# A change to a kernel

A Trainium2 kernel in Tile. Each change is traced through the code before it is run; then its result is given, and at the end why.

## The inputs

From the reference program:

~~~python
D_MODEL = 1024
BATCH = 1
SEQ = 256
DEPTH = 2
CHUNK = 64
Q_BLOCK = 128
RMS_EPS = 1e-6
D_FF = 2816
POOL_WINDOWS = (2, 4, 8, 16)
POOL_GROUP = D_MODEL // 8
POOL_WIDTH = POOL_GROUP * len(POOL_WINDOWS)
FOX_HEADS = 8
FOX_HEAD_DIM = D_MODEL // (2 * FOX_HEADS)
FOX_WIDTH = FOX_HEADS * FOX_HEAD_DIM
AB_IN = POOL_WIDTH + 3 * FOX_WIDTH + FOX_HEADS
AB_MIX = POOL_WIDTH + FOX_WIDTH
MLA_HEADS = 16
MLA_NOPE = 64
MLA_ROPE = 32
MLA_V = 64
MLA_Q_LORA = 256
MLA_KV_LORA = 128
MLA_IN = MLA_Q_LORA + MLA_KV_LORA + MLA_ROPE
ROPE_THETA = 10000.0
N_EVEN = (DEPTH + 1) // 2
N_ODD = DEPTH // 2
N_A_LAYERS = DEPTH // 2
N_B_LAYERS = DEPTH - N_A_LAYERS
EPS = 1e-6
NEG = -1e30
M_HEADS = 8
M_DV = D_MODEL // M_HEADS
M_DQK = M_DV // 2
M_CHUNK = 64
N_QH = 16
N_KVH = 4
HEAD_DIM = 64
CMP_BLOCK = 32
CMP_STRIDE = 16
CMP_HIDDEN = 256
SEL_BLOCK = 64
SEL_TOPK = 16
WINDOW = 512
Q_BLOCK_2 = 64
FORCE_SCORE = 1e4
_drawn_inputs = setup_inputs
def setup_inputs(seed=0):
    out = dict(first_inputs(seed))
    for name, value in second_inputs(seed + 1).items():
        if name != "x":
            out[name + "_2"] = value
    return out
def setup_inputs(seed=0):
    import zlib
    import numpy as np
    out = dict(_drawn_inputs(seed))
    spreads = {}
    factors = {'mla_q_norm': 6.131,
     'mla_kv_norm': 4.02,
     'ffn_norm_2': 3.245,
     'a_g_head_2': 5.45,
     'kv_norm_2': 8.0,
     'cmp_pe_2': 8.0,
     'k_norm_2': 8.0,
     'b_q_norm_2': 8.0}
    for name, (base, spread) in spreads.items():
        noise = np.random.default_rng([zlib.crc32(name.encode()), seed]).standard_normal(out[name].shape)
        drawn = base * np.exp(spread * noise) if base else spread * noise
        out[name] = __import__('jax').numpy.asarray(drawn.astype(out[name].dtype))
    for name, factor in factors.items():
        out[name] = (out[name] * factor).astype(out[name].dtype)
    return out
~~~

## The kernel

This version passes the check below. Parts that the changes do not touch are left out, as marked.

~~~python
from contextlib import ExitStack
import numpy as np
import concourse.bass as bass
import concourse.tile as tile
from concourse import mybir
from concourse._compat import with_exitstack
F32 = mybir.dt.float32
F32R = mybir.dt.float32r
BF = mybir.dt.bfloat16
I32 = mybir.dt.int32
AF = mybir.ActivationFunctionType
ALU = mybir.AluOpType
AX = mybir.AxisListType
PSUM = bass.MemoryType.PSUM
P = 128
T = 256
D = 1024
DFF = 2816
UNIT = 1024
NRAW = 4
NSPL = 8
EPS = 1e-6
NEG = -1e30
# ... lines 24 to 30 stand in the diff
def _constants():
    c = np.zeros((P, C_N), np.float32)
    p = np.arange(P)
    c[:, C_ID:C_ID + P] = np.eye(P)
    c[:, C_TRI:C_TRI + P] = p[:, None] <= p[None, :]
    c[:, C_ONE:C_ONE + P] = 1.0
    c[:, C_MC:C_MC + P] = np.where(p[None, :] > p[:, None], NEG, 0.0)
    c[:, C_MT:C_MT + P] = np.where(p[:, None] > p[None, :], NEG, 0.0)
    c[:, C_MM:C_MM + P] = np.where(p[None, :] // 64 > p[:, None] // 64, NEG, 0.0)
    for t in range(2):
        j = np.arange(16)
        ok = (j[None, :] < 15) & (16 * j[None, :] + 31 <= t * P + p[:, None])
        c[:, C_CMP + 16 * t:C_CMP + 16 * t + 16] = np.where(ok, 0.0, NEG)
    for h in range(8):
        c[[h, 32 + h, 64 + h], C_SEL + h] = 1.0
    c[:, C_V31] = p >= 31
    frq = (10000.0 ** (-np.arange(0, 32, 2) / 32)).astype(np.float32)
# ... lines 48 to 53 stand in the diff
        self.hi, self.lo, self.k0, self.n = hi, lo, k0, n
    def at(self, k, a, b):
        o = (k - self.k0) * self.n
        return self.hi[:, o + a:o + b], self.lo[:, o + a:o + b]
class K:
    def __init__(self, tc, ctx):
        self.tc, self.nc, self.ctx = tc, tc.nc, ctx
        e = ctx.enter_context
        self.cst = e(tc.tile_pool(name="cst", bufs=1))
        self.raw = e(tc.tile_pool(name="raw", bufs=NRAW))
        self.spl = e(tc.tile_pool(name="spl", bufs=NSPL))
        self.xt = e(tc.tile_pool(name="xt", bufs=2))
        self.tmp = e(tc.tile_pool(name="tmp", bufs=2))
        self.mm = e(tc.tile_pool(name="mm", bufs=6, space=PSUM))
        self.tr = e(tc.tile_pool(name="tr", bufs=2, space=PSUM))
        self.plan, self.made = [], []
        self.used = self.freed = 0
    def mat(self, w, c0, c1, k0, k1):
        n = c1 - c0
        if (k1 - k0) * n > UNIT:
            for k in range(k0, k1, UNIT // n):
                self.mat(w, c0, c1, k, k + UNIT // n)
            return
        src = w[k0 * P:k1 * P, c0:c1].rearrange("(c p) n -> p c n", p=P)
        self.plan.append(((k1 - k0) * n, k0, n, [(lambda r: r.rearrange("p (c n) -> p c n", n=n), src)], None))
    def pump(self, n=NSPL):
        nc = self.nc
        while len(self.made) < len(self.plan) and len(self.made) < self.freed + n:
            size, k0, n, srcs, cuts = self.plan[len(self.made)]
            raw = self.raw.tile([P, UNIT], F32, name="raw")
            for view, ap in srcs:
                nc.sync.dma_start(view(raw[:, :size]), ap)
            hi = self.spl.tile([P, UNIT], F32R, name="whi")
            lo = self.spl.tile([P, UNIT], F32R, name="wlo")
            for dst, src in cuts or [(lambda a: a, lambda a: a)]:
                h, l, r = dst(hi[:, :size]), dst(lo[:, :size]), src(raw[:, :size])
                nc.scalar.copy(h, r)
                nc.vector.tensor_sub(l, r, h.bitcast(F32))
            self.made.append(Unit(hi, lo, k0, n))
    def take(self):
        self.pump()
        self.used += 1
        return self.made[self.used - 1]
    def free(self, n=None):
        self.freed = self.used if n is None else self.freed + n
        self.pump()
    def mm3(self, out, x, w, start, stop):
        mm = self.nc.tensor.matmul
        (xh, xl), (wh, wl) = x, w
        mm(out, xh, wh, start=start, stop=False)
        mm(out, xh, wl, start=False, stop=False)
        mm(out, xl, wh, start=False, stop=stop)
    def ws3(self, out, w, x, start, stop):
        mm = self.nc.tensor.matmul
        (xh, xl), (wh, wl) = x, w
        mm(out, wh, xh, start=start, stop=False)
        mm(out, wh, xl, start=False, stop=False)
        mm(out, wl, xh, start=False, stop=stop)
    def pair(self):
        return self.xt.tile([P, 8, T], F32R, name="xh"), self.xt.tile([P, 8, T], F32R, name="xl")
    def bank(self):
        return self.mm.tile([P, 512], F32, name="bank")
    def tbank(self):
        return self.tr.tile([P, 512], F32, name="tbank")
    def rsqrt(self, out, x, n, scale=1.0, eps=0.0, v=None):
        shape = [P, *n] if isinstance(n, tuple) else [P, n]
        u, a, y = (self.tmp.tile(shape, F32, name=f"rs{c}{'x'.join(map(str, shape[1:]))}") for c in "uay")
        v = v or self.nc.gpsimd
        v.tensor_scalar(u, x, 0.5 * scale, 0.5 * eps, op0=ALU.mult, op1=ALU.add)
        v.tensor_scalar(y.bitcast(I32), u.bitcast(I32), -0.5, float(0x5ef759df - 2 ** 31), op0=ALU.mult, op1=ALU.add)
        for it in range(3):
            o = y if it < 2 else out
            if n == 1:
                v.tensor_scalar(a, y, y, u, op0=ALU.mult, op1=ALU.mult)
                v.tensor_scalar(o, a, -1.5, y, op0=ALU.add, op1=ALU.mult)
                continue
            v.tensor_mul(a, y, y)
            v.tensor_mul(a, a, u)
            v.tensor_scalar(a, a, -1.5, None, op0=ALU.add)
            v.tensor_mul(o, a, y)
    def split(self, hi, lo, src):
        self.nc.scalar.copy(hi, src)
        self.nc.vector.tensor_sub(lo, src, hi.bitcast(F32))
    def rms(self, rs, src, n, gain=None):
        nc = self.nc
        junk = self.tmp.tile([P, D], BF, name="junk", bufs=1)
        nc.scalar.activation(junk[:, :n], src, AF.Square, accum_out=rs)
        self.rsqrt(rs, rs, 1, 1.0 / n, EPS)
# ... lines 142 to 145 left out
    def turn(self, t, q):
        nc = self.nc
        xh, xl, _, gain, _ = self.nx
        o = slice(t * P, (t + 1) * P)
        c = slice(q * 4, q * 4 + 4)
        with self.first_up():
            ps = self.tbank().rearrange("p (c n) -> p c n", c=4)
            for i in range(4):
                nc.tensor.transpose(ps[:, i, :], self.H[:, t, (q * 4 + i) * P:(q * 4 + i + 1) * P], self.ident)
            xg = self.tmp.tile([P, 4, P], F32, name="xg")
            nc.vector.tensor_mul(xg, ps, gain[:, c].unsqueeze(2).to_broadcast([P, 4, P]))
            self.split(xh[:, c, o], xl[:, c, o], xg)
    def lead(self, rs=None):
# ... lines 159 to 161 left out
        xh, xl = self.pair()
        self.known = rs is not None
        if rs is None:
            rs = self.tmp.tile([P, 2], F32, name="rs")
        self.nx = (xh, xl, rs, *self.gains.pop(0))
    def scales(self, t):
        _, _, rs, _, final = self.nx
# ... lines 169 to 179 left out
        r1 = pool.tile([P, 2], F32, name="r1", bufs=2)
        self.rms(r1[:, 0:1], h, D)
        junk = self.tmp.tile([P, D], BF, name="junk", bufs=1)
        nc.scalar.activation(junk, g, AF.Square, scale=r1[:, 0:1], accum_out=r1[:, 1:2])
        self.rsqrt(r, r1[:, 1:2], 1, 1.0 / D, EPS)
        nc.vector.tensor_mul(r, r, r1[:, 0:1])
        nc.scalar.mul(h, g, r1[:, 0:1])
    def first(self, us, dots, then=None):
        n = len(us) // 4
        with self.in_order():
            for i, u in enumerate(us):
                dots(u, 0)
                if i in (n - 1, 2 * n - 1):
                    self.turn(1, (i + 1) // n - 1)
            self.scales(1)
            for i, u in enumerate(us):
                dots(u, 1)
                self.free(1)
                if then and i == n:
                    then()
    def tail(self, us, dots, add, then={}):
        self.lead()
        with self.in_order():
# ... lines 203 to 207 left out
            with self.first_up():
                for n in range(2):
                    add(0, n)
# ... lines 211 to 213 left out
            for i, u in enumerate(us[:k]):
                for n in range(2):
                    dots(u, 1, n)
                if i < 2 and self.nx:
                    self.turn(0, i)
                self.free(1)
            if self.nx:
                self.scales(0)
            for n in range(2):
                for u in us[k:]:
                    dots(u, 1, n)
                with self.first_up():
                    add(1, n)
                if not self.nx:
                    self.store(1, n)
        self.free()
# ... lines 230 to 232 left out
    def rows(self, cols, out=None):
        nc = self.nc
        ps = self.tbank()[:, :T]
# ... lines 236 to 250 left out
    def ffn(self, hooks=None, then=None):
        nc = self.nc
        xh, xl, rs = self.nx[:3]
        tk = [slice(0, P), slice(P, T)]
        with ExitStack() as ctx:
# ... lines 256 to 262 left out
            def act(j, t, g, u, w):
                s = self.tmp.tile([P, 512], F32, name="sil")
                nc.scalar.activation(s[:, :w], g, AF.Silu, scale=rs[:, t:t + 1])
                nc.vector.scalar_tensor_tensor(s[:, :w], u, rs[:, t:t + 1], s[:, :w], op0=ALU.mult, op1=ALU.mult)
                def turn():
                    n = w // P
                    pt = self.tbank().rearrange("p (c n) -> p c n", c=4)
                    for c in range(n):
                        nc.tensor.transpose(pt[:, c, :], s[:, c * P:(c + 1) * P], self.ident)
                    self.split(hh[:, j * 4:j * 4 + n, tk[t]], hl[:, j * 4:j * 4 + n, tk[t]], pt[:, :n, :])
# ... lines 273 to 311 left out
            def add(t, n):
# ... lines 313 to 326 left out
        for _ in self.mixer(yh, yl, then):
            pass
    def mixer(self, yh, yl, then={}):
# ... lines 330 to 344 left out
        def add(t, n):
# ... lines 346 to 359 left out
        r = self.tmp.tile([P, 512], F32, name="sil")[:8].rearrange("p (a t) -> p a t", a=2)
# ... lines 361 to 370 left out
        ps = self.tbank()
# ... lines 372 to 375 left out
    def attention(self, pool, heads, q, k, v, yh, yl, y0, mask, extra=None, scale=None, fill=None):
        nc = self.nc
        mm = nc.tensor.matmul
        pairs = heads // 2
        S = {}
# ... lines 381 to 416 left out
        def turn(p):
            e0, e1 = S[p]
            S[p] = []
            for j in range(2):
                pt = self.tbank()[:, :384]
                nc.tensor.transpose(pt[:, 0:P], e0[:, j], self.ident)
                nc.tensor.transpose(pt[:, P:T], e1[:, j, :P], self.ident)
                nc.tensor.transpose(pt[:, T:384], e1[:, j, P:], self.ident)
                et = pool.tile([P, 384], F32, name="et", bufs=3)
                (nc.vector.tensor_copy if j else nc.scalar.copy)(et, pt)
                S[p].append(et)
        def values(p):
            po = self.bank()[:, :T]
            for j in range(2):
                h = 2 * p + j
                et = S[p][j]
# ... lines 433 to 445 left out
        self.drain(self.mixer(yh, yl), pairs, turn, values, True)
    def drain(self, out, pairs, turn, values, order=False):
# ... lines 448 to 457 left out
        for _ in out:
# ... lines 459 to 469 left out
    def cols3(self, xh, xl, n, us=None, c0=0, free=True):
# ... lines 471 to 479 left out
    def col(self, xh, xl):
        u = self.take()
        ps = self.bank()[:, :T]
        for k in range(8):
            self.ws3(ps, u.at(k, 0, P), (xh[:, k, :], xl[:, k, :]), k == 0, k == 7)
        self.free()
        return ps
    def fox(self, bias):
        nc = self.nc
        xh, xl, rs = self.nx[:3]
        with ExitStack() as ctx:
# ... lines 491 to 508 left out
            qT = pool.tile([P, 4, T], F32, name="qT")
# ... lines 510 to 514 left out
            sums = pool.tile([P, 2, 16 + T], F32, name="sums")
# ... lines 516 to 531 left out
                df = self.tmp.tile([P, 512], F32, name="sil")[:, :T]
# ... lines 533 to 550 left out
                    y = self.tmp.tile([P, 512], F32, name="sil")[:, :T]
# ... lines 552 to 574 left out
    def rope_tables(self, positions):
# ... lines 576 to 579 left out
        with self.tc.tile_pool(name="rope", bufs=1) as pool:
# ... lines 581 to 605 left out
        sw = self.tmp.tile([P, 512], F32, name="sil")[:, :T]
# ... lines 607 to 610 left out
    def mla(self):
        nc = self.nc
        xh, xl, rs = self.nx[:3]
        with ExitStack() as ctx:
# ... lines 615 to 622 left out
            rq = pool.tile([P, 2], F32, name="rq")
# ... lines 624 to 630 left out
            def latent_kv(t):
# ... lines 632 to 636 left out
                def turn():
                    pt = self.tbank()[:, :P]
                    nc.tensor.transpose(ptr[:32, o], cn[:, t, 384:], self.ident)
                    nc.tensor.transpose(pt, cn[:, t, 256:384], self.ident)
                    nc.scalar.mul(ch[:, 2, o], pt, gc[:, 2:3])
                    nc.vector.scalar_tensor_tensor(cl[:, 2, o], pt, gc[:, 2:3], ch[:, 2, o].bitcast(F32), op0=ALU.mult,
                                                   op1=ALU.subtract)
                return turn
            def latent_q(t):
                o = slice(t * P, (t + 1) * P)
                nc.vector.tensor_copy(cn[:, t, :256], pq[t])
                def turn():
                    pt = self.tbank()[:, :T].rearrange("p (c n) -> p c n", c=2)
                    for c in range(2):
                        nc.tensor.transpose(pt[:, c, :], cn[:, t, c * P:(c + 1) * P], self.ident)
                    for c in range(2):
                        nc.scalar.mul(ch[:, c, o], pt[:, c], gc[:, c:c + 1])
                        nc.vector.scalar_tensor_tensor(cl[:, c, o], pt[:, c], gc[:, c:c + 1], ch[:, c, o].bitcast(F32),
                                                       op0=ALU.mult, op1=ALU.subtract)
# ... lines 656 to 689 left out
            qT = pool.tile([96, 16, T], F32, name="qT")
            kT = pool.tile([96, 16, T], F32, name="kT")
            v = pool.tile([P, 2, 1024], F32, name="v")
            def queries(i):
                us = [self.take(), self.take()]
                def dots(a):
                    ps = self.bank()[:, :T]
                    for z, u in enumerate(us):
                        self.ws3(ps, u.at(z, a, a + P), (ch[:, z, :], cl[:, z, :]), z == 0, z == 1)
                    return ps
                for c in range(2):
                    ps = dots(512 + c * P)
                    qr = self.tmp.tile([P, 512], F32, name="sil")[:, :T]
                    sw = self.rope(qr, ps, P)
                    for j in range(4):
                        o = slice(32 * j, 32 * j + 32)
                        (nc.gpsimd if j > 1 else nc.vector).tensor_add(qT[64:96, 8 * i + 4 * c + j, :], qr[o], sw[o])
                    for z in range(2):
                        ps = dots((2 * c + z) * P)
                        h = 8 * i + 4 * c + 2 * z
                        nc.scalar.copy(qT[:64, h, :], ps[:64])
                        (nc.vector.tensor_copy if z else nc.scalar.copy)(qT[:64, h + 1, :], ps[64:])
                if i:
                    self.free()
# ... lines 714 to 752 left out
    def dots2(self, xh, xl, ps, u, t, n0, n1):
        for k in range(u.k0, min(u.k0 + UNIT // u.n, 8)):
            self.mm3(ps, (xh[:, k, t * P:(t + 1) * P], xl[:, k, t * P:(t + 1) * P]), u.at(k, n0, n1), k == 0, k == 7)
    def tok3(self, xh, xl, ps, us, n0, n1):
        for t in range(2):
            for u in us:
                self.dots2(xh, xl, ps[t], u, t, n0, n1)
    def mlstm(self, bias):
        nc = self.nc
        mm = nc.tensor.matmul
        xh, xl, rs = self.nx[:3]
        with ExitStack() as ctx:
# ... lines 765 to 771 left out
            def gate(t, c, ps):
                o = sg[:, t, c:c + ps.shape[-1]]
                nc.scalar.activation(o, ps, AF.Tanh, scale=hs[:, t:t + 1])
                nc.gpsimd.tensor_scalar(o, o, 0.5, 0.5, op0=ALU.mult, op1=ALU.add)
# ... lines 776 to 783 left out
            def decay():
# ... lines 785 to 794 left out
                pa = self.tbank()
# ... lines 796 to 836 left out
            S = {}
# ... lines 838 to 858 left out
            def finish(pn, h0, n):
                r = pool.tile([P, 4, 2, 3], F32, name="hr", bufs=2)[:, :, :, :n]
                num = [x.rearrange("p (h d) -> p h d", d=129)[:, :n, :128] for x in pn]
                for t in range(2):
# ... lines 863 to 865 left out
                    sq = pool.tile([P, 3, P], F32, name="sq", bufs=2)
# ... lines 867 to 879 left out
            def turn(h0, n):
                c = slice(h0, h0 + n)
                for t in range(2):
                    o = slice(t * P, (t + 1) * P)
                    ps = self.tbank().rearrange("p (c n) -> p c n", c=4)[:, :n]
                    for i in range(n):
                        nc.tensor.transpose(ps[:, i, :], y[:, t, (h0 + i) * P:(h0 + i + 1) * P], self.ident)
                    xg = self.tmp.tile([P, 4, P], F32, name="xg")[:, :n]
                    nc.vector.tensor_mul(xg, ps, gh[:, c].unsqueeze(2).to_broadcast([P, n, P]))
                    self.split(yh[:, c, o], yl[:, c, o], xg)
# ... lines 890 to 892 left out
            for h in range(8):
                if h in (0, 3):
                    ps = [self.bank()[:, :264] for _ in range(2)]
                if h < 6:
                    self.tok3(xh, xl, ps, [self.take()], 0, 264)
                    self.free()
                    weigh(h + 2)
                if h in (2, 5):
                    for t in range(2):
                        gate(t, 496 if h == 2 else 760, ps[t])
                g = h // 3
                h0, n = groups[g]
                if h == 6:
                    turn(*groups[0])
                if h == h0:
                    pn = [self.bank()[:, :387] for _ in range(2)]
                apply(h, pn, h - h0)
                if h == h0 + n - 1:
                    finish(pn, h0, n)
            self.mix_out(yh, yl, {2: lambda: turn(*groups[1]), 5: lambda: turn(*groups[2])})
    def plan_kv(self, w):
        for c in (0, 512, 1024):
            self.mat(w, c, c + 512, 0, 8)
    def kv(self, ctx, w2):
        nc = self.nc
        per = self.ctx.enter_context(self.tc.tile_pool(name="per", bufs=1))
        self.kT = per.tile([P, 2, 2, T], F32, name="kTs")
        self.vv = per.tile([P, 2, 2, T], F32, name="vvs")
        self.kc = per.tile([P, 4, 32], F32, name="kcs")
        self.vc = per.tile([P, 4, 64], F32, name="vcs")
        self.kq = per.tile([P, 3], F32, name="kq")
        nc.vector.tensor_scalar(self.kq, self.g[:, G_KN:G_KN + 3], self.g[:, G_QN:G_QN + 1], 0.125, op0=ALU.mult, op1=ALU.mult)
        nc.gpsimd.memset(self.kc, 0.0)
        cp = self.cp = ctx.enter_context(self.tc.tile_pool(name="cmp", bufs=1))
# ... lines 927 to 931 left out
        xh, xl, rs = self.nx[:3]
        def spread(t, cx):
            pt = self.tbank().rearrange("p (c n) -> p c n", c=4)
            for c in range(4):
                nc.tensor.transpose(pt[:, c, :], cx[:, c * P:(c + 1) * P], self.ident)
            for j in range(2):
                src = pt[64 * j:64 * j + 64]
                copy = nc.scalar.copy if j else nc.vector.tensor_copy
                copy(tk4[:64, :, j, t * P:(t + 1) * P], src)
                if t:
                    copy(tk4[64:, :, j, P - 1:T - 1], src)
                else:
                    copy(tk4[64:, :, j, :P - 1], src[:, :, 1:])
        def branch(b, ps):
            kn = self.tmp.tile([P, 512], F32, name="sil").rearrange("p (t h d) -> p t h d", t=2, d=64)
            sq = self.tmp.tile([P, 4, P], F32, name="xg").rearrange("p a (z d) -> p (a z) d", d=64)
            r = self.tmp.tile([P, 8], F32, name="hrr8")
            for t in range(2):
                nc.scalar.activation(sq[:, 4 * t:4 * t + 4], ps[t][:, :T].rearrange("p (h d) -> p h d", d=64), AF.Square,
                                     scale=rs[:, t:t + 1])
            nc.vector.tensor_reduce(r, sq, axis=AX.X, op=ALU.add)
            self.rsqrt(r, r, 8, 1.0 / 64, EPS)
            for t in range(2):
                q = r[:, 4 * t:4 * t + 4]
                nc.gpsimd.tensor_scalar(q, q, rs[:, t:t + 1], None, op0=ALU.mult)
                nc.vector.tensor_mul(kn[:, t], ps[t][:, :T].rearrange("p (h d) -> p h d", d=64),
                                     q.unsqueeze(2).to_broadcast([P, 4, 64]))
                nc.scalar.mul(self.vv[:, t, b, :], ps[t][:, T:], rs[:, t:t + 1])
            def turn():
                pt = self.tbank().rearrange("p (c n) -> p c n", c=2)
                for t in range(2):
                    for c in range(2):
                        nc.tensor.transpose(pt[:, c, t * P:(t + 1) * P], kn[:, t, 2 * c:2 * c + 2].rearrange("p h d -> p (h d)"),
                                            self.ident)
                nc.vector.tensor_scalar(self.kT[:, :, b, :], pt, self.kq[:, 1 + b:2 + b], None, op0=ALU.mult)
            return turn
        with ExitStack() as inner:
            pool = inner.enter_context(self.tc.tile_pool(name="kv", bufs=1))
            ps = [self.bank(), self.bank()]
            self.first([self.take() for _ in range(4)], lambda u, t: self.dots2(xh, xl, ps[t], u, t, 0, 512))
            cx = pool.tile([P, 2, 512], F32, name="cx")
            for t in range(2):
                nc.scalar.mul(cx[:, t, :], ps[t], rs[:, t:t + 1])
            turns = []
            for b in range(2):
                ps = [self.bank(), self.bank()]
                for i in range(4):
                    self.tok3(xh, xl, ps, [self.take()], 0, 512)
                    self.free()
# ... lines 981 to 984 left out
                    if b == 0 and i == 3:
                        self.turn(0, 0)
                    if b == 1 and i == 0:
                        self.turn(0, 1)
                if b:
                    turns.pop()()
                turns.append(branch(b, ps))
        return turns[0]
    def plan_cmp(self, w1):
        self.mat(w1, 0, 256, 0, 16)
    def cmp_build(self, b):
# ... lines 996 to 1000 left out
        for i in range(2):
            src = self.tk[:, b, :, 16 * i:16 * i + 240].rearrange("p h (c j s) -> p j h c s", j=8, s=2)[..., 0]
            pe = self.pe[:, b * 16 + 8 * i:b * 16 + 8 * i + 8]
            ex = self.tmp.tile([P, 512], F32, name="sil").rearrange("p (j h c) -> p j h c", h=4, c=16)[:, :, :, :15]
            nc.vector.tensor_add(ex, src, pe.unsqueeze(2).unsqueeze(3).to_broadcast([P, 8, 4, 15]))
            self.split(*[e[:, 8 * i:8 * i + 8, :, :15] for e in self.ex], ex)
    def cmp_prod(self, b, late):
        nc = self.nc
        ps = self.bank()[:, :T]
        for q in range(4):
            u = self.take()
            for j in range(q * 4, q * 4 + 4):
                self.mm3(ps, [e[:, j].rearrange("p h c -> p (h c)") for e in self.ex], u.at(j, 0, T), j == 0, j == 15)
            self.free()
        hid = self.cp.tile([P, T], F32, name="hid")
        nc.scalar.activation(hid, ps, AF.Silu)
        late.append(lambda: self.cmp_turn(b, hid, late))
    def cmp_turn(self, b, hid, late):
        nc = self.nc
        pt = self.tbank()[:, :T].rearrange("p (c n) -> p c n", c=2)
        for c in range(2):
            nc.tensor.transpose(pt[:, c, :], hid[:, c * P:(c + 1) * P], self.ident)
        if b == 0:
            ht = self.cp.tile([P, 2, P], F32, name="ht")
            nc.scalar.copy(ht, pt)
            pk = self.tbank()[:, :64]
# ... lines 1027 to 1029 left out
            self.head_norm(kn, pk.unsqueeze(1), None, 1)
            def keys():
                kt = self.tbank()[:64, :P]
                nc.tensor.transpose(kt, kn[:, 0, :], self.ident)
                kv4 = kt.rearrange("p (h c) -> p h c", c=32)[:, :, :15]
                nc.vector.tensor_scalar(self.kc[:64, :, :15], kv4, self.kq[:64, 0:1], None, op0=ALU.mult)
                nc.vector.tensor_scalar(self.kc[64:, :, 16:31], kv4, self.kq[:64, 0:1], None, op0=ALU.mult)
            late.append(keys)
            return
        hr = self.tk.rearrange("p a h n -> p (a h n)")[:, :1024].rearrange("p (c h n) -> p c h n", c=2, h=4)
        for c in range(2):
            nc.vector.tensor_copy(
                hr[:, c].rearrange("p h (g s) -> p h g s", g=4),
                pt[:, c, :].rearrange("p (h s) -> p h s", h=4).unsqueeze(2).to_broadcast([P, 4, 4, 32]))
        def values():
            pk = self.tbank()[:, :T].rearrange("p (h d) -> p h d", d=64)
            for h in range(4):
                for c in range(2):
                    nc.tensor.matmul(pk[:, h, :], hr[:, c, h, :], self.w2s[:, 1, c, :], start=c == 0, stop=c == 1,
                                     skip_group_check=True)
            nc.scalar.copy(self.vc, pk)
        late.append(values)
    def head_norm(self, out, ps, rs, n):
        nc = self.nc
        sq = self.tmp.tile([P, 4, P], F32, name="xg").rearrange("p a b -> p (a b)")[:, :n * 64]
        sq = sq.rearrange("p (h d) -> p h d", d=64)
        r = self.tmp.tile([P, n], F32, name=f"hrr{n}")
        nc.scalar.activation(sq, ps, AF.Square, scale=1.0 if rs is None else rs)
        nc.vector.tensor_reduce(r, sq, axis=AX.X, op=ALU.add)
        self.rsqrt(r, r, n, 1.0 / 64, EPS)
        if rs is not None:
            nc.vector.tensor_scalar(r, r, rs, None, op0=ALU.mult)
# ... lines 1062 to 1068 stand in the diff
        mm = nc.tensor.matmul
        xh, xl, rs = self.nx[:3]
        with ExitStack() as ctx:
            pool = ctx.enter_context(self.tc.tile_pool(name="nsa", bufs=1))
            kz = pool.tile([P, 4, 2, 2, T], F32, name="kz")
            nc.gpsimd.memset(kz[64:, :, 0], 0.0)
            nc.gpsimd.memset(kz[:64, :, 1], 0.0)
            for h in range(4):
                o = slice(64 * (h % 2), 64 * (h % 2) + 64)
                for j in range(2):
                    (nc.scalar.copy if j else nc.vector.tensor_copy)(kz[64 * j:64 * j + 64, h, j], self.kT[o, h // 2])
            vz = pool.tile([P, 4, 2, P], F32, name="vz")
            nc.gpsimd.memset(vz, 0.0)
            for g in range(4):
                o = slice(32 * g, 32 * g + 32)
                nc.vector.tensor_copy(vz[o, :, g // 2, 64 * (g % 2):64 * (g % 2) + 64], self.vc[o])
# ... lines 1085 to 1156 stand in the diff
            S = {}
            def logits(p):
                h = p // 2
                p0 = self.bank().rearrange("p (j b s) -> p j b s", j=2, b=2)
                p1 = [self.bank().rearrange("p (b s) -> p b s", b=2) for _ in range(2)]
                for j in range(2):
                    mm(p0[:, j], qT[:, p, :P], kz[:, h, j, :, :P], start=j == 0, stop=False, skip_group_check=True)
                    mm(p1[j], qT[:, p, P:], kz[:, h, j], start=True, stop=False, skip_group_check=True)
                    mm(p1[j][:, :, P:], self.identb, m2, start=False, stop=True, skip_group_check=True)
                mm(p0.rearrange("p j b s -> p (j b) s"), self.identb, m4, start=False, stop=True, skip_group_check=True)
                S[p] = [p0, *p1]
            def soft(p):
                st = pool.tile([P, 3, 3, 4], F32, name="st", bufs=2)
                es = []
                for i, x in enumerate(S[p]):
                    n = P if i == 0 else T
                    m = 4 if i == 0 else 2
                    x3 = x.rearrange("p j b s -> p (j b) s") if i == 0 else x
                    nm = st[:, 0, i, :m]
                    nc.vector.tensor_reduce(nm, x3, axis=AX.X, op=ALU.max, negate=True)
                    if i == 0:
                        nm2 = nm.rearrange("p (j b) -> p j b", b=2)
                        nc.vector.tensor_mul(nm2, nm2, rq[:, 0, 2 * p:2 * p + 2].unsqueeze(2).to_broadcast([P, 2, 2]))
                    else:
                        nc.vector.tensor_scalar(nm, nm, rq[:, 1, 2 * p + i - 1:2 * p + i], None, op0=ALU.mult)
                    e = pool.tile([P, m, n], F32, name=f"e{i}", bufs=2)
                    for b in range(m):
                        h = 2 * p + (b // 2 if i == 0 else i - 1)
                        nc.scalar.activation(e[:, b], x3[:, b], AF.Exp, bias=st[:, 0, i, b:b + 1],
                                             scale=rq[:, min(i, 1), h:h + 1],
                                             accum_out=st[:, 1, i, b:b + 1])
                    nc.vector.reciprocal(st[:, 2, i, :m], st[:, 1, i, :m])
                    g = gt[:, min(i, 1), 16:].rearrange("p (b h) -> p h b", b=2)
                    g = g[:, 2 * p:2 * p + 2, :] if i == 0 else g[:, 2 * p + i - 1, :]
                    s = st[:, 2, i, :m].rearrange("p (j b) -> p j b", b=2) if i == 0 else st[:, 2, i, :m]
                    nc.vector.tensor_mul(s, s, g)
                    nc.gpsimd.tensor_mul(e, e, st[:, 2, i, :m].unsqueeze(2).to_broadcast([P, m, n]))
                    es.append(e)
                S[p] = es
            def turn(p):
                e0, *e1 = S[p]
                S[p] = []
                for j in range(2):
                    et = pool.tile([P, 2, 384], F32, name="et", bufs=3)
                    for b in range(2):
                        pt = self.tbank()[:, :384]
                        nc.tensor.transpose(pt[:, :P], e0[:, 2 * j + b], self.ident)
                        nc.tensor.transpose(pt[:, P:T], e1[j][:, b, :P], self.ident)
                        nc.tensor.transpose(pt[:, T:], e1[j][:, b, P:], self.ident)
                        (nc.scalar.copy if b else nc.vector.tensor_copy)(et[:, b], pt)
                    S[p].append(et)
# ... lines 1208 to 1227 stand in the diff
@with_exitstack
def kernel_body(
    ctx, tc, cst, x, positions, norm_ffn, norm_mix, norm_final, ffn_w_gate, ffn_w_up, ffn_w_down, ab_w_in,
    ab_b_forget, pool_w, pool_scale, ab_w_out, mla_w_in, mla_q_norm, mla_kv_norm, mla_w_q_b,
    mla_w_kv_b, mla_w_out, ffn_norm_2, ffn_w_in_2, ffn_w_out_2, mix_norm_2, a_w_in_2, a_b_if_2,
    a_g_head_2, a_w_out_2, kv_norm_2, kv_w_2, cmp_pe_2, cmp_w1_2, cmp_w2_2, k_norm_2, b_w_in_2,
    b_q_norm_2, b_w_out_2, out, stop=99,
):
    nc = tc.nc
    k = K(tc, ctx)
    k.out = out.rearrange("b (t p) d -> p (b t) d", p=P)
    k.H = k.cst.tile([P, 2, D], F32, name="H")
    k.c = k.cst.tile([P, C_N], F32, name="c")
    k.ident = k.c[:, C_ID:C_ID + P]
    rows = k.cst.tile([P, 2, P], F32, name="rows")
    gcols = k.cst.tile([P, 2, P], F32, name="gcols")
    xv = x.rearrange("b (t p) d -> p (b t) d", p=P)
# ... lines 1245 to 1247 left out
    ps = k.tbank()[:, :8]
    nc.tensor.transpose(ps, rows[:8, 1, :], k.ident[:8, :8])
# ... lines 1250 to 1256 left out
    for q in range(2):
        k.turn(0, q)
    k.scales(0)
    k.pump()
    def row(at, ap, n, i=0):
        nc.sync.dma_start(rows[at:at + n, i, :], ap)
    def late():
# ... lines 1264 to 1279 left out
        nc.sync.dma_start(bf, ab_b_forget.to_broadcast([P, 8]))
        nc.sync.dma_start(bif, a_b_if_2.rearrange("l a h -> l (a h)").to_broadcast([P, 16]))
    def later(_):
        for i in range(2):
            ps = k.tbank()[:, :P]
            nc.tensor.transpose(ps, rows[:, i, :], k.ident)
# ... lines 1286 to 1292 left out
        nc.vector.tensor_copy(k.sel, k.c[:, C_SEL:C_SEL + 8].unsqueeze(2).to_broadcast([P, 8, P]))
# ... lines 1294 to 1297 left out
    def cast(at, n, name):
        t = k.cst.tile([P, n], BF, name=name)
        nc.vector.tensor_copy(t, k.c[:, at:at + n])
# ... lines 1301 to 1323 left out
    def gains(at, n):
        return [(k.g[:, at + 8 * i:at + 8 * i + 8], False) for i in range(n)]
# ... lines 1326 to 1330 left out
    def open_fin():
        pool = fin.enter_context(tc.tile_pool(name="fin", bufs=1))
        w = pool.tile([P, D], F32, name="w")
        nc.scalar.dma_start(w, norm_final.unsqueeze(0).to_broadcast([P, D]))
        k.final = (pool, w)
    rest = []
    steps = [
        lambda: k.ffn({1: later}),
# ... lines 1339 to 1346 left out
        lambda: rest.append(k.kv(cmp, cmp_w2_2)),
        lambda: (k.ffn({0: lambda l: k.cmp_build(0), 1: lambda l: k.cmp_prod(0, l), 2: lambda l: k.cmp_build(1),
                        3: lambda l: k.cmp_prod(1, l)}, rest.pop()), cmp.close()),
# ... lines 1350 to 1360 left out
def kernel(**inputs):
# ... lines 1362 to 1367 left out
    args = [nc.dram_tensor(n, a.shape, mybir.dt.from_np(a.dtype), kind="ExternalInput").ap() for n, a in arrays.items()]
# ... lines 1369 to 1373 left out
~~~

## The check

Each version is built for the chip and then run in the instruction-level simulator with its race detector on. The run must end, and the outputs must be finite and agree with the reference within bounds. A version can fail by a data race, a semaphore race, a deadlock, NaN or inf, wrong values, a read of memory that it has not written, or a refusal by the build. The simulator fills memory that was never written with NaN and refuses most reads of bytes that still belong to an earlier tile. Tile gives a tile its slot at its first write; tiles of one tag take their slots in the order in which the code first writes them, while other ready work may be reordered; a deadlock over slots is found when the kernel is built.

## Change 1, to the kernel above

~~~diff
--- before.py
+++ after.py
@@ -24,7 +24,8 @@
 HIGH = 100
 C_ID, C_TRI, C_ONE, C_MC, C_MT, C_MM, C_CMP, C_SEL, C_V31, C_FRQ, C_SGN, C_CNT = (
     0, 128, 256, 384, 512, 640, 768, 800, 808, 809, 810, 811)
-C_N = 827
+C_BLK = 827
+C_N = 829
 G_FFN, G_MIX, G_FFN2, G_MIX2, G_KV, G_MQ, G_MKV, G_PS, G_HEAD, G_KN, G_QN = (
     0, 32, 48, 80, 96, 104, 106, 107, 111, 119, 122)
 G_N = 123
@@ -48,6 +49,8 @@
     c[:, C_FRQ] = frq[p % 16]
     c[:, C_SGN] = np.where(p % 32 < 16, -1.0, 1.0)
     c[:, C_CNT:C_CNT + 16] = np.arange(1, 17)
+    c[:64, C_BLK] = 1.0
+    c[64:, C_BLK + 1] = 1.0
     return c
 class Unit:
     def __init__(self, hi, lo, k0, n):
@@ -1062,7 +1065,9 @@
         nc.vector.tensor_mul(out, ps, r.unsqueeze(2).to_broadcast([P, n, 64]))
     def plan_nsa(self, w, wo):
         self.mat(w, 0, 512, 0, 8)
-        self.mat(w, 512, 1072, 0, 8)
+        self.mat(w, 1024, 1072, 0, 8)
+        for c in range(512, 1024, P):
+            self.mat(w, c, c + P, 0, 8)
         self.plan_out(wo)
     def nsa(self):
         nc = self.nc
@@ -1085,72 +1090,92 @@
             qT = pool.tile([P, 8, T], F32, name="qT")
             gt = pool.tile([P, 2, 48], F32, name="gt")
             rq = pool.tile([P, 2, 16], F32, name="rq")
-            def evac(parts, t, h0):
+            r2 = pool.tile([P, 2], F32, name="r2")
+            pct = pool.tile([P, 4, T], F32, name="pct")
+            def norms(h, n):
+                r = rq[:, :, h:h + n]
+                for t in range(2):
+                    nc.gpsimd.tensor_scalar(r[:, t], r[:, t], r2[:, t:t + 1], None, op0=ALU.mult)
+                self.rsqrt(r, r, (2, n), 1.0 / 64, EPS)
+                for t in range(2):
+                    nc.gpsimd.tensor_scalar(r[:, t], r[:, t], rs[:, t:t + 1], None, op0=ALU.mult)
+            ps = [self.bank(), self.bank()]
+            self.first([self.take() for _ in range(4)], lambda u, t: self.dots2(xh, xl, ps[t], u, t, 0, 512))
+            nc.gpsimd.tensor_mul(r2, rs, rs)
+            raws = []
+            for t in range(2):
                 raw = self.tmp.tile([P, 512], F32, name="sil")
                 sq = self.tmp.tile([P, 4, P], F32, name="xg").rearrange("p a b -> p (a b)")
-                o = 0
-                for ps in parts:
-                    n = ps.shape[-1]
-                    nc.scalar.copy(raw[:, o:o + n], ps)
-                    nc.scalar.activation(sq[:, o:o + n], ps, AF.Square, scale=rs[:, t:t + 1])
-                    o += n
-                nc.vector.tensor_reduce(rq[:, t, h0:h0 + 8], sq.rearrange("p (h d) -> p h d", d=64), axis=AX.X, op=ALU.add)
-                return raw
-            def turn(raw, t, c0):
-                pt = self.tbank().rearrange("p (c n) -> p c n", c=4)
+                nc.scalar.copy(raw, ps[t])
+                nc.scalar.activation(sq, ps[t], AF.Square)
+                nc.vector.tensor_reduce(rq[:, t, :8], sq.rearrange("p (h d) -> p h d", d=64), axis=AX.X, op=ALU.add)
+                raws.append(raw)
+            norms(0, 8)
+            def gates():
+                u = self.take()
+                ps = self.bank()[:48, :T]
+                for k in range(8):
+                    self.ws3(ps, u.at(k, 0, 48), (xh[:, k, :], xl[:, k, :]), k == 0, k == 7)
+                self.free()
+                gT = pool.tile([48, T], F32, name="gT")
+                nc.scalar.copy(gT, ps)
+                def turn():
+                    pt = self.tbank()[:, :96].rearrange("p (t n) -> p t n", t=2)
+                    for t in range(2):
+                        nc.tensor.transpose(pt[:, t], gT[:, t * P:(t + 1) * P], self.ident[:48, :48])
+                    nc.vector.tensor_mul(gt, pt, rs.unsqueeze(2).to_broadcast([P, 2, 48]))
+                    gf = gt.rearrange("p t h -> p (t h)")
+                    nc.scalar.activation(gf, gf, AF.Exp, scale=-1.0)
+                    nc.gpsimd.tensor_scalar(gf, gf, 1.0, None, op0=ALU.add)
+                    nc.vector.reciprocal(gf, gf)
+                    nc.gpsimd.tensor_scalar(gt[:, 0, :16], gt[:, 0, :16], self.c[:, C_V31:C_V31 + 1], None, op0=ALU.mult)
+                return turn
+            def queries(c):
+                ps = self.col(xh, xl)
+                nc.vector.tensor_copy(qT[:, c], ps)
+                sq = self.tmp.tile([P, 4, P], F32, name="xg").rearrange("p a b -> p (a b)")[:, :T]
+                nc.scalar.activation(sq, ps, AF.Square)
+                def sums():
+                    ss = self.tbank()[:, :4].rearrange("p (t n) -> p t n", t=2)
+                    for t in range(2):
+                        mm(ss[:, t], sq[:, t * P:(t + 1) * P], self.c[:, C_BLK:C_BLK + 2], start=True, stop=True,
+                           skip_group_check=True)
+                    nc.vector.tensor_copy(rq[:, :, 2 * c:2 * c + 2], ss)
+                return sums
+            def compressed(h0, t):
+                ps = self.tbank()[:, :P]
                 for c in range(4):
-                    nc.tensor.transpose(pt[:, c, :], raw[:, c * P:(c + 1) * P], self.ident)
-                nc.vector.tensor_copy(qT[:, c0:c0 + 4, t * P:(t + 1) * P], pt)
-            ps = [self.bank(), self.bank()]
-            self.first([self.take() for _ in range(4)], lambda u, t: self.dots2(xh, xl, ps[t], u, t, 0, 512))
-            raws = [evac([ps[t]], t, 0) for t in range(2)]
-            pa = [self.bank()[:, :256] for _ in range(2)]
-            pb = [self.bank()[:, :304] for _ in range(2)]
-            for i in range(8):
-                u = self.take()
-                self.tok3(xh, xl, pa, [u], 0, 256)
-                self.tok3(xh, xl, pb, [u], 256, 560)
-                self.free()
-                if i == 4:
-                    for t in range(2):
-                        turn(raws[t], t, 0)
-            raws = [evac([pa[t], pb[t][:, :256]], t, 8) for t in range(2)]
-            for t in range(2):
-                nc.scalar.mul(gt[:, t, :], pb[t][:, 256:304], rs[:, t:t + 1])
-                turn(raws[t], t, 4)
-            rqf = rq.rearrange("p t h -> p (t h)")
-            self.rsqrt(rqf, rqf, 32, 1.0 / 64, EPS)
-            for t in range(2):
-                nc.vector.tensor_scalar(rq[:, t], rq[:, t], rs[:, t:t + 1], None, op0=ALU.mult)
-            gf = gt.rearrange("p t h -> p (t h)")
-            nc.scalar.activation(gf, gf, AF.Exp, scale=-1.0)
-            nc.vector.tensor_scalar(gf, gf, 1.0, None, op0=ALU.add)
-            nc.vector.reciprocal(gf, gf)
-            nc.vector.tensor_scalar(gt[:, 0, :16], gt[:, 0, :16], self.c[:, C_V31:C_V31 + 1], None, op0=ALU.mult)
-            pct = pool.tile([P, 4, T], F32, name="pct")
-            for t in range(2):
-                ps = self.bank()[:, :T]
-                for c in range(8):
-                    mm(ps[:, c * 32:c * 32 + 32], qT[:, c, t * P:(t + 1) * P], self.kc[:, c // 2, :], start=True, stop=True,
-                       skip_group_check=True)
-                pc = self.tmp.tile([P, 512], F32, name="sil").rearrange("p (h c) -> p h c", c=32)
+                    mm(ps[:, c * 32:c * 32 + 32], qT[:, h0 // 2 + c, t * P:(t + 1) * P], self.kc[:, h0 // 4 + c // 2, :],
+                       start=True, stop=True, skip_group_check=True)
+                pc = self.tmp.tile([P, 512], F32, name="sil")[:, :T].rearrange("p (h c) -> p h c", c=32)
                 nc.gpsimd.memset(pc, 0.0)
                 p3 = pc[:, :, :16]
                 nc.vector.tensor_mul(p3, ps.rearrange("p (h c) -> p h c", c=16),
-                                     rq[:, t].unsqueeze(2).to_broadcast([P, 16, 16]))
-                nc.vector.tensor_add(p3, p3, self.c[:, C_CMP + 16 * t:C_CMP + 16 * t + 16].unsqueeze(1).to_broadcast([P, 16, 16]))
-                mx = pool.tile([P, 16], F32, name="mx", bufs=2)
+                                     rq[:, t, h0:h0 + 8].unsqueeze(2).to_broadcast([P, 8, 16]))
+                nc.vector.tensor_add(p3, p3, self.c[:, C_CMP + 16 * t:C_CMP + 16 * t + 16].unsqueeze(1).to_broadcast([P, 8, 16]))
+                mx = pool.tile([P, 8], F32, name="mx", bufs=2)
                 nc.vector.tensor_reduce(mx, p3, axis=AX.X, op=ALU.max)
-                nc.vector.tensor_sub(p3, p3, mx.unsqueeze(2).to_broadcast([P, 16, 16]))
+                nc.vector.tensor_sub(p3, p3, mx.unsqueeze(2).to_broadcast([P, 8, 16]))
                 nc.scalar.activation(p3, p3, AF.Exp)
                 nc.vector.tensor_reduce(mx, p3, axis=AX.X, op=ALU.add)
                 nc.vector.reciprocal(mx, mx)
-                nc.vector.tensor_mul(mx, mx, gt[:, t, :16])
-                nc.vector.tensor_mul(p3, p3, mx.unsqueeze(2).to_broadcast([P, 16, 16]))
-                pt = self.tbank().rearrange("p (h n) -> p h n", h=4)
-                for h in range(4):
-                    nc.tensor.transpose(pt[:, h, :], pc[:, 4 * h:4 * h + 4, :].rearrange("p g c -> p (g c)"), self.ident)
-                nc.scalar.copy(pct[:, :, t * P:(t + 1) * P], pt)
+                nc.vector.tensor_mul(mx, mx, gt[:, t, h0:h0 + 8])
+                nc.vector.tensor_mul(p3, p3, mx.unsqueeze(2).to_broadcast([P, 8, 16]))
+                def turn():
+                    pt = self.tbank()[:, :T].rearrange("p (h n) -> p h n", h=2)
+                    for h in range(2):
+                        nc.tensor.transpose(pt[:, h, :], pc[:, 4 * h:4 * h + 4, :].rearrange("p g c -> p (g c)"), self.ident)
+                    nc.scalar.copy(pct[:, h0 // 4:h0 // 4 + 2, t * P:(t + 1) * P], pt)
+                return turn
+            gate = gates()
+            for t in range(2):
+                pt = self.tbank().rearrange("p (c n) -> p c n", c=4)
+                for c in range(4):
+                    nc.tensor.transpose(pt[:, c, :], raws[t][:, c * P:(c + 1) * P], self.ident)
+                (nc.scalar.copy if t else nc.vector.tensor_copy)(qT[:, :4, t * P:(t + 1) * P], pt)
+            sums = [queries(4)]
+            gate()
+            later = [compressed(0, t) for t in range(2)]
             yh, yl = self.pair()
             m4 = self.mcb.unsqueeze(1).to_broadcast([P, 4, P])
             m2 = self.mcb.unsqueeze(1).to_broadcast([P, 2, P])
@@ -1208,20 +1233,34 @@
             def values(p):
                 h = p // 2
                 po = self.bank()[:, :T]
-                mm(po, vz[:, h, p % 2, :], pct[:, h, :], start=True, stop=False, skip_group_check=True)
                 for j in range(2):
                     o = po[64 * j:64 * j + 64]
                     for b in range(2):
                         et = S[p][j][:, b]
-                        mm(o, self.vv[:, 0, b, h * 64:h * 64 + 64], et[:, :T], start=False, stop=False, skip_group_check=True)
-                        mm(o[:, P:], self.vv[:, 1, b, h * 64:h * 64 + 64], et[:, T:], start=False, stop=b == 1,
+                        mm(o, self.vv[:, 0, b, h * 64:h * 64 + 64], et[:, :T], start=b == 0, stop=False, skip_group_check=True)
+                        mm(o[:, P:], self.vv[:, 1, b, h * 64:h * 64 + 64], et[:, T:], start=False, stop=False,
                            skip_group_check=True)
+                mm(po, vz[:, h, p % 2, :], pct[:, h, :], start=False, stop=True, skip_group_check=True)
                 self.split(yh[:, p, :], yl[:, p, :], po)
             for s in range(8):
                 logits(s)
                 if s > 1:
                     values(s - 2)
                 soft(s)
+                if s < 3:
+                    sums.append(queries(5 + s))
+                if s < 4:
+                    sums.pop(0)()
+                if s == 3:
+                    norms(8, 8)
+                if s < 2:
+                    later.pop(0)()
+                elif s < 4:
+                    pass
+                elif s < 6:
+                    later.append(compressed(8, s - 4))
+                else:
+                    later.pop(0)()
                 if s:
                     turn(s - 1)
             self.drain(self.mixer(yh, yl), 8, turn, values)
~~~

### Trace

1. The diff in order, without judgement.
   - Constants: `C_BLK = 827`, `C_N = 829`; column 827 is 1 on partitions 0-63, column 828 is 1 on 64-127.
   - `plan_nsa`: one unit for columns 1024-1072, then four units of 128 columns from 512.
   - `nsa` front: new tiles `r2`, `gT`; `pct` allocated earlier; helpers `norms`, `gates`, `queries`, `compressed`. Tags `sil`, `xg`, `bank`, `tbank`, `mx`; `rq` is filled in two halves.
   - `values`: the `pct` matmul moves from first to last in the group, with new start/stop flags.
   - Loop over `s`: `queries`, `sums`, `norms(8, 8)`, `compressed(8, t)` and its turns are interleaved.

2. Constants. Rows 0-63 of a query column pair hold the even head and 64-127 the odd head. The matmul of `sq[:, tP:(t+1)P]` (128x128) against `self.c[:, 827:829]` gives [128 tokens, 2 heads]. Both operands are F32 in SBUF and the output is PSUM. The host array starts from `np.zeros((P, C_N))`, so the rest of both columns is 0. This agrees with `rq[:, :, 2c:2c+2]`.

3. Weight order. Is each unit taken in planned order? Column 0-512 has 8*512 = 4096 elements, so 4 units, taken by `first`. Columns 1024-1072 have 8*48 = 384, one unit, taken by `gates`. Each 128-column piece is 8*128 = 1024, exactly UNIT, one unit, taken by `self.col` for c = 4, 5, 6, 7. Planned and taken orders coincide, and each take has its own `free()`.

4. Slots. Could tags cycle into a deadlock?
   - `sil` has 2 slots: `raws` fill both and are read by the transposes before `compressed(0, 0)` writes. Then `pc` for t = 0, 1 fill both until the turns at s = 0, 1; `compressed(8, ·)` writes at s = 4, 5.
   - `xg`: sq of query 4, then of query 5 at s = 0, then `sums` of 4 releases the first slot before query 6 at s = 1. At most two are alive.
   - `bank` has 6: `logits(s)` takes 3, `values` 1, `col` 1, and `soft(s)` releases the three. With `gates` the demand is also below 6.
   - `tbank` tiles are evacuated right after their matmuls.
   No later first write is needed to release an earlier slot in these lines.

5. Gates. Output `self.bank()[:48, :T]` takes 48 stationary columns; `nc.scalar.copy(gT, ps)` writes all of [48, T]. The transposes use a 48x48 identity and fill [128, 2, 48] in PSUM. `gt` is then written by VectorE, and GpSimd touches only `gt` and `self.c`, both in SBUF. The Trainium skill's PSUM page bars GpSimd from PSUM, and no new GpSimd line has a PSUM operand: `norms` works on `rq` and `r2`, `memset` on `pc`. Legal.

6. Norms. Previously the square took `scale=rs`; now the raw sum of squares is multiplied by `r2 = rs*rs`, which is the same quantity. `rsqrt` gets `n = (2, 8)` and makes [P, 2, 8] temporaries, matching `rq[:, :, h:h+8]`. `rq[:, t, :8]` is written by `tensor_reduce` before `norms(0, 8)`. For heads 8-15, the `sums` list runs:
   - s = 0 appends 5, pops 4.
   - s = 1 appends 6, pops 5.
   - s = 2 appends 7, pops 6.
   - s = 3 pops 7, then `norms(8, 8)`.
   The first reader is `soft(4)`, and `qT[:, 4..7]` are written by s = 2 at the latest. Written in time.

7. PSUM flags in `values`. Does the moved matmul accumulate correctly? For j = 0, partitions 0-63: `start=b == 0` over all 256 columns, then adds. For j = 1, partitions 64-127 get their own start. By the skill's PSUM page, `first_mm` clears only the quadrants the matmul writes, so j = 1 does not disturb j = 0. The final `mm(po, vz..., start=False)` covers 128 partitions whose bits are all set, so it adds. The `ss` matmuls each start in one bank, but on disjoint columns with single matmuls; a clear of the bits leaves data. This closes.

8. `pct`: who writes which rows, and when does `values` read them? The write is `nc.scalar.copy(pct[:, h0 // 4:h0 // 4 + 2, t * P:(t + 1) * P], pt)`, inside `turn`, hence at the pop, not at the call of `compressed`. The read is `pct[:, h, :]` with `h = p // 2`, all 256 tokens.
   - `later` starts as the two turns of h0 = 0. s = 0 pops t = 0, s = 1 pops t = 1: `pct[:, 0:2]` is complete.
   - s = 2: `values(0)` reads row 0. s = 3: `values(1)` row 0. s = 4: `values(2)` row 1. s = 5: `values(3)` row 1. All written.
   - s = 4 appends `compressed(8, 0)`, s = 5 appends `compressed(8, 1)`. Neither pops, so `pct[:, 2:4]` has no writer yet.
   - s = 6: `logits(6)`, then `values(4)`, which reads `pct[:, 2, :]`; only after `soft(6)` does `later.pop(0)()` write `pct[:, 2:4, 0:128]`.
   - s = 7: `values(5)` reads `pct[:, 2, :]`, whose columns 128-255 are still unwritten; the pop writing `pct[:, 2:4, 128:256]` comes after.

9. Can anything else save that read? `pct` has one allocation in `nsa`; there is no memset of it, and the only printed writer is the copy in `turn`. The old code filled all of it before the loop, in the removed `for t in range(2)` block. Tile derives dependencies from code order, so a read coded before the write becomes a write-after-read edge: the copy waits for the matmul, not the reverse. Reordering cannot place the copy first. `values(6)` and `values(7)`, left to `drain`, come after both pops, but `values(4)` has already been issued in the loop.

10. How it shows. Row 2 of `pct` is 1 KiB per partition that nobody wrote under this tile. It holds either the simulator's NaN fill or bytes of an earlier pool's tile, and both are reads of memory this version did not write. The matmul with `vz` would carry it into `yh`. It is certain on every schedule, with no build refusal or slot cycle found ahead of it.

11. Weighing: units, slots, legality, norms and PSUM flags close. The `pct` read at s = 6 does not close, and it is met in the first run of `nsa`. A NaN downstream would only be its consequence. The forecast is a failure by reading unwritten memory, in `values(4)`.

Verdict before the run: it reads memory that it has not written, or goes out of bounds (chance of passing: 3 in 100).

### Result

The version read memory that it had not written, or went out of bounds.

~~~text
RuntimeError: Attempt to read data for sbuf tensor pct_14540 (id: 2448) accessed memory that's potentially conflicting with
  - hh_12872 (line 260, id: 2168)
~~~

## Trying a fix

Step 8 found it: `pct_14540` is the tile whose rows 2 and 3 lack a writer at `values(4)`, and `hh_12872` (line 260) is the earlier tile still holding those bytes. Both h0 = 8 turns must run before s = 6.

~~~diff
--- before.py
+++ after.py
@@ -1258,8 +1258,9 @@
                 elif s < 4:
                     pass
-                elif s < 6:
-                    later.append(compressed(8, s - 4))
-                else:
-                    later.pop(0)()
+                elif s == 4:
+                    later.extend([compressed(8, t) for t in range(2)])
+                elif s == 5:
+                    for t in range(2):
+                        later.pop(0)()
                 if s:
                     turn(s - 1)
~~~

`norms(8, 8)` at s = 3 precedes both `compressed(8, t)` calls at s = 4, and both turns at s = 5 fill `pct[:, 2:4]` before `values(4)`. The two `sil` and `mx` slots suffice, since the first pair of turns ended at s = 1; each `tbank` is evacuated at once. What remains is a value error that the first fault hid, in the new gate or norm arithmetic, which recounts correctly. Chance of passing: 88 in 100.

The patched version passed the check.

The pass confirms that running both h0 = 8 turns at s = 5 cures the fault; the patched version was not run on a chip. It gives up the spread of that work over s = 4 to 7: both `compressed` calls now stand at s = 4 and both turns at s = 5. "Must run before s = 6" is too strong: a place in s = 6 ahead of `values(4)` would also do.

## Why change 1 failed

A read needs a write that comes earlier in code order; Tile's edges follow that order, and a write inside a closure enters the program when the closure is called. The rule rests on the code and the message. Before the change, the removed `for t in range(2)` block filled all of `pct` ahead of the loop.

On a chip (not run) the code implies stale bytes multiplied by `vz` and added to `po`: wrong attention output for pairs 4 and 5.

The trace in hindsight. The forecast before the run was right, by the real cause. Steps 8 and 9 decided it and hold: the first placed the write "at the pop, not at the call of `compressed`" and ran `later` trip by trip, and the second ruled out any other writer or a helpful reordering.

Step 10 left open whether NaN fill or another tile's bytes would be met; the message settles it as the bytes of an earlier tile. It names no instruction, so `values(4)` as the reader rests on code order.

The slot and flag findings of steps 4 and 7 agree with the patched version's pass in the simulator, which settles nothing about the chip. Step 4 rests partly on left-out lines of the mixer.

To carry over. When a change splits a producer into a call and a deferred closure inside a software-pipelined loop, list for each trip which slice the popped closure writes and which slice that trip's consumer reads, in code order. The second half of the data needs the same check as the first.
